# A change to a kernel

A Trainium2 kernel in Tile. Each change is traced through the code before it is run; then its result is given, and at the end why.

## The inputs

From the reference program:

~~~python
D_MODEL = 1024
BATCH = 1
SEQ = 1024
DEPTH = 1
CHUNK = 64
N_META = 16
Q_BLOCK = 128
D_MIX = D_MODEL
FOX_HEADS = 8
FOX_HEAD_DIM = 64
FOX_WIDTH = FOX_HEADS * FOX_HEAD_DIM
HG_HEADS = 4
HG_EXPAND = 128
HG_HEAD_V = (D_MIX - FOX_WIDTH) // HG_HEADS
HG_K = HG_HEADS * HG_EXPAND
HG_V = HG_HEADS * HG_HEAD_V
D_FF = -(-8 * D_MODEL // (3 * 256)) * 256
EPS = 1e-6
MASK_VALUE = -1e30
LOG_F_MIN = -30.0
IN_SIZES = (FOX_WIDTH, FOX_WIDTH, FOX_WIDTH, FOX_HEADS, HG_K, HG_K, HG_V, HG_V)
IN_COLS = sum(IN_SIZES)
kernel_name = "hymba_fox_hgrn2_hybrid_trunk"
_drawn_inputs = setup_inputs
def setup_inputs(seed: int = 0) -> dict:
    key = jax.random.key(seed)
    ks = jax.random.split(key, 14)
    nrm = lambda k, shape, s: jax.random.normal(k, shape, jnp.float32) * s
    return {
        "x": nrm(ks[0], (BATCH, SEQ, D_MODEL), 1.0),
        "meta": nrm(ks[1], (N_META, D_MODEL), 1.0),
        "norm_mix_w": 1.0 + nrm(ks[2], (DEPTH, D_MODEL), 0.02),
        "w_in": nrm(ks[3], (DEPTH, D_MODEL, IN_COLS), D_MODEL ** -0.5),
        "fox_f_bias": 2.0 + nrm(ks[4], (DEPTH, FOX_HEADS), 0.5),
        "hgrn_lb_raw": nrm(ks[5], (DEPTH, HG_K), 1.0),
        "hgrn_norm_w": 1.0 + nrm(ks[6], (DEPTH, HG_HEAD_V), 0.02),
        "w_out": nrm(ks[7], (DEPTH, D_MIX, D_MODEL), D_MIX ** -0.5),
        "norm_ffn_w": 1.0 + nrm(ks[8], (DEPTH, D_MODEL), 0.02),
        "w_ffn_gate": nrm(ks[9], (DEPTH, D_MODEL, D_FF), D_MODEL ** -0.5),
        "w_ffn_up": nrm(ks[10], (DEPTH, D_MODEL, D_FF), D_MODEL ** -0.5),
        "w_ffn_down": nrm(ks[11], (DEPTH, D_FF, D_MODEL), D_FF ** -0.5),
        "norm_final_w": 1.0 + nrm(ks[12], (D_MODEL,), 0.02),
    }
def setup_inputs(seed=0):
    import zlib
    import numpy as np
    out = dict(_drawn_inputs(seed))
    spreads = {}
    factors = {'meta': 3.198,
     'norm_mix_w': 3.728,
     'hgrn_norm_w': 6.38,
     'norm_ffn_w': 12.284,
     'norm_final_w': 8.34}
    for name, (base, spread) in spreads.items():
        noise = np.random.default_rng([zlib.crc32(name.encode()), seed]).standard_normal(out[name].shape)
        drawn = base * np.exp(spread * noise) if base else spread * noise
        out[name] = __import__('jax').numpy.asarray(drawn.astype(out[name].dtype))
    for name, factor in factors.items():
        out[name] = (out[name] * factor).astype(out[name].dtype)
    return out
~~~

## The kernel

This version passes the check below. Parts that the changes do not touch are left out, as marked.

~~~python
import math
from contextlib import ExitStack
import concourse.bass as bass
import concourse.tile as tile
from concourse import mybir
from concourse._compat import with_exitstack
from concourse.masks import make_identity
F32 = mybir.dt.float32
F32R = mybir.dt.float32r
I32 = mybir.dt.int32
AF = mybir.ActivationFunctionType
ALU = mybir.AluOpType
AX = mybir.AxisListType
PSUM = bass.MemoryType.PSUM
DRAM = bass.MemoryType.DRAM
P = 128
D = 1024
KT = D // P
META = 16
SEQ = 1024
L = META + SEQ
SK = L % P
U0 = P - META
UW = U0 + L
UA = P + SEQ // 2
NT = SEQ // P
HEADS = 8
HD = 64
HGH = 4
DFF = 2816
FT = DFF // P
EPS = 1e-6
CUBE = 0.5 ** (1.0 / 3.0)
BIG = 1e30
ECLAMP = 2.0 ** 60
HF_MIN = -41.0
DIRECT = 0
ORDER = (0, 1, 4, 2, 5, 3, 6, 7)
XJ = 0
WTAGS = ("w_hi", "w_lo", "w_st", "w_st")
WARM = 12
LOG_F_MIN = -30.0
C_FQ, C_FK, C_FV, C_FF, C_HQ, C_HF, C_HI, C_HG = 0, 512, 1024, 1536, 1544, 2056, 2568, 3080
def f32(ap):
    return ap.bitcast(F32)
@with_exitstack
def hybrid_trunk(
    ctx: ExitStack,
    tc: tile.TileContext,
    x: bass.AP,
    meta: bass.AP,
    norm_mix_w: bass.AP,
    w_in: bass.AP,
    fox_f_bias: bass.AP,
    hgrn_lb_raw: bass.AP,
    hgrn_norm_w: bass.AP,
    w_out: bass.AP,
    norm_ffn_w: bass.AP,
    w_ffn_gate: bass.AP,
    w_ffn_up: bass.AP,
    w_ffn_down: bass.AP,
    norm_final_w: bass.AP,
    out: bass.AP,
):
    nc = tc.nc
    vec, act, pool, pe, sync = nc.vector, nc.scalar, nc.gpsimd, nc.tensor, nc.sync
    act.preload_act_table_set("natural_log_exp_and_others")
    dram = ctx.enter_context(tc.tile_pool(name="dram", bufs=1, space=DRAM))
    v_dram = dram.tile([NT + 1, P, HEADS, P], F32, name="v_dram")
    hv_dram = dram.tile([NT + 1, P, HGH * P], F32, name="hv_dram")
    nl_dram = dram.tile([HEADS, L], F32, name="nl_dram")
    mix_dram = dram.tile([KT, P, SEQ], F32, name="mix_dram")
    QN = ("A11", "A12", "A22", "S1", "S2", "S3", "S4")
    h_q = {n: [dram.tile([2, P, 512], F32, name=f"{n}_{d}") for d in range((FT // 2 + 1) // 2)] for n in QN}
    h_dram = dram.tile([NT, P, D], F32, name="h_dram")
    left = lambda name, bufs=1: tc.tile_pool(name=name, bufs=bufs, side="left", reuse_waits="tile")
    right = lambda name, bufs=1: tc.tile_pool(name=name, bufs=bufs, side="right", reuse_waits="tile")
    edge = ctx.enter_context(right("edge", 4))
    w2h_pool, norm_pool = right("w2h"), right("norm", 2)
    w2h, npool = w2h_pool.__enter__(), norm_pool.__enter__()
    xm = npool.tile([P, D], F32, name="xt", tag="xt", bufs=3)
    sync.dma_start(out=xm[:META], in_=meta)
    wb = npool.tile([P, D], F32, name="wb", bufs=1)
    sync.dma_start(out=wb, in_=norm_mix_w[0, :].partition_broadcast(P))
    const = ctx.enter_context(left("const"))
    ident = const.tile([P, P], F32, name="ident")
    make_identity(nc, ident)
    zero = const.tile([P, P], F32, name="zero")
    pool.memset(zero, 0.0)
    small = ctx.enter_context(left("small", 4))
    consts = const.tile([P, 2], F32, name="consts")
    pool.memset(consts[:, 0:1], EPS)
    pool.memset(consts[:, 1:2], math.log(CUBE))
    def mean_parts(ss, n, rows):
        b, nb = (edge.tile([P, 1], F32, name=n_, tag=n_)[:rows] for n_ in ("ms_b", "ms_n"))
        vec.tensor_scalar(nb, ss, -1.0 / n, -EPS, ALU.mult, ALU.add)
        vec.tensor_scalar(b, ss, 1.0 / n, EPS, ALU.mult, ALU.add)
        return b, nb
    def rstd(ss, n, rows, width, part=None):
        v = edge.tile([P, 8], F32, name="rs_v", tag="rs_v")[:rows, :width]
        y = small.tile([P, 8], F32, name="rs_y", tag="rs_y")[:rows, :width]
        t = edge.tile([P, 8], F32, name="rs_t", tag="rs_t")[:rows, :width]
        b, nb = part or (consts[:rows, 0:1], -EPS)
        act.activation(y, ss, AF.Ln, bias=b, scale=1.0 / n)
        act.activation(y, y, AF.Exp, bias=consts[:rows, 1:2], scale=-0.5)
        vec.tensor_scalar(v, ss, -1.0 / n, nb, ALU.mult, ALU.add)
        if width == 1:
            vec.scalar_tensor_tensor(t, y, v, y, ALU.mult, ALU.mult)
        else:
            vec.tensor_mul(t, y, y)
            vec.tensor_mul(t, t, v)
        vec.scalar_tensor_tensor(y, t, 3.0 * CUBE * CUBE, y, ALU.add, ALU.mult)
        return y
    w1 = ctx.enter_context(left("w1", 2))
    u_pools = left("uh"), left("ul")
    uh, ul = (p_.__enter__() for p_ in u_pools)
    ua_hi = uh.tile([P, KT, UA], F32R, name="ua_hi", tag="ua_hi")
    ub_hi = [uh.tile([P, KT // 2, UW - UA], F32R, name=f"ub_hi{g}", tag=f"ub_hi{g}") for g in range(2)]
    ua_lo = ul.tile([P, KT, UA], F32R, name="ua_lo", tag="ua_lo")
    ub_lo = ul.tile([P, KT, UW - UA], F32R, name="ub_lo", tag="ub_lo")
    def u_k(k, col, n):
        if col < UA:
            return ua_hi[:, k, col:col + n], ua_lo[:, k, col:col + n]
        c = slice(col - UA, col - UA + n)
        return ub_hi[k // 4][:, k % 4, c], ub_lo[:, k, c]
    def u_half(g, col, n):
        ks = slice(4 * g, 4 * g + 4)
        if col < UA:
            return ua_hi[:, ks, col:col + n], ua_lo[:, ks, col:col + n]
        c = slice(col - UA, col - UA + n)
        return ub_hi[g][:, :, c], ub_lo[:, ks, c]
    psg = ctx.enter_context(tc.tile_pool(name="psg", bufs=2, space=PSUM))
    ps_pool = tc.tile_pool(name="ps", bufs=2, space=PSUM)
    ps = ps_pool.__enter__()
    def bank(tag, bufs=None):
        return (psg if tag in ("g", "o") else ps).tile([P, 512], F32, name=tag, tag=tag, **({"bufs": bufs} if bufs else {}))
    dense = lambda: bank("dense", 3)
    hold = []
    def later(ins):
        for h_ in hold:
            after(ins, h_)
        return ins
    def split(hi, lo, src, engine=None):
        later(act.copy(hi, src))
        return later((engine or vec).tensor_sub(lo, src, f32(hi)))
    def norm_transpose(xt, rows, wb, xn_pool, col, um=None):
        xn = xn_pool.tile([P, D], F32, name="xn", tag="xn")
        junk = xn
        ss = edge.tile([P, 1], F32, name="ss", tag="ss")
        act.activation(junk[:rows], xt[:rows], AF.Square, accum_out=ss[:rows])
        r = rstd(ss[:rows], D, rows, 1)
        vec.scalar_tensor_tensor(xn[:rows], xt[:rows], r, wb[:rows], ALU.mult, ALU.mult)
        for g in range(2):
            pt = bank("tr")
            p3 = pt.rearrange("p (k t) -> p k t", t=P)
            for k in range(4):
                pe.transpose(p3[:, k, :rows], xn[:rows, (4 * g + k) * P:(4 * g + k + 1) * P], ident[:rows, :rows])
            if um is not None:
                hi, lo = (um[:, 4 * g:4 * g + 4, r0:r0 + rows] for r0 in (0, 32))
                vec.tensor_copy(hi, p3[:, :, :rows])
# ... lines 161 to 165 left out
    def load_m(c0, wsrc, engine=None):
        st = w1.tile([P, KT, P], F32, name="w_st", tag="w_st")
        sync.dma_start(out=st, in_=wsrc.rearrange("(k p) c -> p k c", p=P)[:, :, c0:c0 + P])
        hi = w1.tile([P, KT, P], F32R, name="w_hi", tag="w_hi")
        lo = w1.tile([P, KT, P], F32R, name="w_lo", tag="w_lo")
        split(hi, lo, st, engine)
        return hi, lo
    def after(ins, other):
        tc.add_manual_dep(ins.ins, other.ins.name,
                          mybir.DependencyInfo(mybir.DependencyClass.NoSync, mybir.DependencyReason.DATA), reason="order")
    def mm3(o, ah, al, bh, bl, first=True, last=True, skip=False):
        pe.matmul(o, lhsT=ah, rhs=bh, start=first, stop=False, skip_group_check=skip)
        pe.matmul(o, lhsT=ah, rhs=bl, start=False, stop=False, skip_group_check=skip)
        pe.matmul(o, lhsT=al, rhs=bh, start=False, stop=last, skip_group_check=skip)
    def form1(w, c0, n):
        o = dense()
        hi, lo = w
        for k in range(KT):
            mm3(o[:, :n], hi[:, k, :], lo[:, k, :], *u_k(k, U0 + c0, n), k == 0, k == KT - 1)
        return o[:, :n]
    FULL = ((0, 272), (272, 256), (528, 512))
    REAL = ((META, 512), (META + 512, 512))
    def load_w2(pool_, c0, n, name, tags=("w_st",) * 4, between=None, late=None):
        full = [pool_.tile([P, KT, n], F32R, name=name + s_, bufs=1) for s_ in "hl"]
        for j in range(4):
            st = w1.tile([P, 2 * n + (0 if n == 512 else 48)], F32, name="w_st", tag=tags[j])[:, :2 * n]
            st = st.rearrange("p (k c) -> p k c", k=2)
            sync.dma_start(out=st, in_=w_in[0, j * 256:(j + 1) * 256, c0:c0 + n].rearrange("(k p) c -> p k c", p=P))
            if between:
                between(j)
            low = split(*(w[:, 2 * j:2 * j + 2] for w in full), st)
            if late and j == 0:
                after(low, late)
        return full
    def form2(w, col, c0, n, rows=P, v=None):
        o = dense()
        for k in range(KT):
            mm3(o[:rows, :n], *(u_k(k, col, rows) if v is None else (t[:, k, :rows] for t in v)),
                w[0][:, k, c0:c0 + n], w[1][:, k, c0:c0 + n], k == 0, k == KT - 1)
        return o
    def meta_stack(um):
        pool.memset(f32(um), 0.0)
        for r0, s_ in zip((0, 32), (ua_hi, ua_lo)):
            pool.tensor_copy(um[:, :, r0:r0 + META], s_[:, :, U0:U0 + META])
        return um
    def meta_product(um, w, c0, n):
        o = dense()
        for k in range(KT):
            for i in range(2):
                pe.matmul(o[:48, :n], lhsT=um[:, k, :], rhs=w[i][:, k, c0:c0 + n],
                          start=k == 0 and i == 0, stop=k == KT - 1 and i == 1)
        return o
    def meta_out(dst, o, n):
        act.copy(dst, o[:META, :n])
        vec.tensor_add(dst, dst, o[32:48, :n])
    def meta_rows(um, dst, w, c0, n):
        meta_out(dst, meta_product(um, w, c0, n), n)
    TILES = [(NT, META, U0)] + [(t, P, U0 + META + t * P) for t in range(NT)]
    with ExitStack() as norm_ctx:
# ... lines 225 to 227 left out
        def hi_tile(slot, rows, col):
            o = meta_product(um, whi, 0, 512) if slot == NT else form2(whi, col, 0, 512, rows, flips.pop(slot, None))
            def out():
                hvt = npool.tile([P, HGH * P], F32, name="hvt", tag="hvt")
                if slot == NT:
                    meta_out(hvt[:rows], o, 512)
                else:
                    act.copy(hvt, o)
                sync.dma_start(out=hv_dram[slot, :rows], in_=hvt[:rows])
            return out
        xts = {0: xm}
        flips = {}
        def load_x(i):
            xts[i] = npool.tile([P, D], F32, name="xt", tag="xt", bufs=3)
            sync.dma_start(out=xts[i], in_=x[0, TILES[i][0] * P:(TILES[i][0] + 1) * P, :])
        for i, (slot, rows, col) in enumerate(TILES):
            if i == 0:
                wu = bank("o", 1)
                for _ in range(WARM):
                    pe.matmul(wu[:, :P], lhsT=zero, rhs=zero, start=True, stop=True)
            elif i not in xts:
                load_x(i)
            xt = xts[i]
            if slot == NT:
                um = npool.tile([P, KT, P], F32R, name="um", bufs=1)[:, :, :48]
                pool.memset(f32(um), 0.0)
                um_last = norm_transpose(xt, rows, wb, npool, col, um)
                for r0, s_ in zip((0, 32), (ua_hi, ua_lo)):
                    pool.tensor_copy(s_[:, :, U0:U0 + META], um[:, :, r0:r0 + META])
                whi = load_w2(w2h, C_HI, 512, "whi", WTAGS, lambda j: load_x(1) if j == XJ else None, um_last)
                continue
            norm_transpose(xt, rows, wb, npool, col)
            if slot < NT and slot % 2:
                flips[slot] = [npool.tile([P, KT, P], F32R, name=n_, tag=n_) for n_ in ("uf_hi", "uf_lo")]
                for g in range(2):
                    for f, s_ in zip(flips[slot], u_half(g, col, P)):
                        pool.tensor_copy(f[:, 4 * g:4 * g + 4, ::-1], s_)
            if i == 3:
                meta_late()
            evac_ = hi_tile(*TILES[i - 1])
            if i == 1:
                meta_late = evac_
            else:
                evac_()
        hi_tile(*TILES[-1])()
    fbias = const.tile([P, 32], F32, name="fbias")[:, :HEADS]
    sync.dma_start(out=fbias, in_=fox_f_bias[0, :].partition_broadcast(P))
    lbraw = const.tile([P, HGH], F32, name="lbraw")
    sync.dma_start(out=lbraw, in_=hgrn_lb_raw[0, :].rearrange("(h p) -> p h", p=P))
    hnw = const.tile([P, 1], F32, name="hnw")
    sync.dma_start(out=hnw, in_=hgrn_norm_w[0, :].rearrange("(p o) -> p o", o=1))
    lbe = const.tile([P, HGH], F32, name="lbe")
    vec.tensor_sub(lbe, lbraw, lbraw)
    act.activation(lbe, lbe, AF.Exp)
    lbs = const.tile([P, HGH], F32, name="lbs")
    vec.reciprocal(lbs, lbe)
    vec.tensor_mul(lbs, lbs, lbe)
    lb = edge.tile([P, HGH], F32, name="lb", bufs=1)
    vec.tensor_sub(lb, lbs, lbs)
    omlb = edge.tile([P, HGH], F32, name="omlb", bufs=1)
    vec.tensor_scalar(omlb, lb, -1.0, 1.0, ALU.mult, ALU.add)
    lnomlb = edge.tile([P, HGH], F32, name="lnomlb", bufs=1)
    act.activation(lnomlb, omlb, AF.Ln)
    fv_pool = left("fv", 2)
    fv = fv_pool.__enter__()
    hg_pool = right("hg", 2)
    hg = hg_pool.__enter__()
    def keep(t, pattern, base, cm):
        pool.affine_select(out=t, in_=t, pattern=pattern, compare_op=ALU.is_ge, fill=0.0, base=base, channel_multiplier=cm)
    mbase = hg.tile([P, 2, P], F32, name="mbase", bufs=1)
    pool.memset(mbase, 1.0)
    for r, (b0, cm) in enumerate(((0, 1), (127, -1))):
        mb3 = mbase[:, r, :].rearrange("p (a b) -> p a b", b=4)
        keep(mb3, [[4, 32], [1, 4]], -b0, -cm)
        keep(mb3, [[-4, 32], [0, 4]], b0, cm)
    mbase = mbase.bitcast(I32).rearrange("p r t -> p (r t)").unsqueeze(1).to_broadcast([P, 2, 256])
    mlev = {}
    for lev in (4, 8, 16):
        m = hg.tile([P, 256], F32, name=f"mlev{lev}", bufs=1)
        pool.memset(m, 1.0)
        m5 = m.rearrange("p (k r a b) -> p r k a b", k=2, r=2, b=lev)
        for r, (b0, cm) in enumerate(((0, 1), (127, -1))):
            keep(m5[:, r], [[0, 2], [-2 * lev, 64 // lev], [0, lev]], b0, cm)
            keep(m5[:, r], [[0, 2], [2 * lev, 64 // lev], [0, lev]], lev - 1 - b0, -cm)
        mlev[lev] = m.bitcast(I32).rearrange("p (a b) -> p a b", b=lev)
    reset4 = hg.tile([P, 512], F32, name="reset4", bufs=1)
    pool.memset(reset4, 1.0)
    pool.memset(reset4.rearrange("p (a b) -> p a b", b=4)[:, :, 0:1], 0.0)
    kdmT = hg.tile([P, P], F32, name="kdmT", bufs=1)
    pool.memset(kdmT, 0.0)
    def fox_v(wv, z, tiles):
        for slot, rows, col in tiles:
            if slot == NT:
                um = meta_stack(hg.tile([P, 512], F32R, name="um", tag="hX", bufs=3)[:, :KT * 48].rearrange("p (k c) -> p k c", c=48))
                oa, ob = (hg.tile([P, 512], F32, name="vm", tag=tag) for tag in ("ge", "gs"))
# ... lines 323 to 327 left out
            vt = fv.tile([P, HEADS, P], F32R, name="vt", tag="vt", bufs=1)
# ... lines 329 to 332 left out
            sync.dma_start(out=v_dram[slot, :rows], in_=f32(vt[:rows]))
            vec.tensor_add(z[:rows, slot, :], ob[:rows, 256:264], fbias[:rows])
    def fox_gates(z):
        az = fv.tile([P, NT + 1, HEADS], F32, name="az", bufs=1)
        act.activation(az, z, AF.Abs)
        act.activation(az, az, AF.Exp, scale=-1.0)
        act.activation(az, az, AF.Ln, bias=1.0)
        vec.tensor_scalar(z, z, 0.0, None, ALU.min)
        vec.tensor_sub(z, z, az)
        nlT = fv.tile([HEADS, L], F32, name="nlT", tag="wvh", bufs=1)
        for (dst, slots) in ((0, (NT,)), (META, (0, 1, 2, 3)), (META + 512, (4, 5, 6, 7))):
            pt = bank("tr")
            rows = META if slots[0] == NT else P
            for j, s in enumerate(slots):
                pe.transpose(pt[:HEADS, j * P:j * P + rows], z[:rows, s, :], ident[:rows, :rows])
            act.copy(nlT[:, dst:dst + rows * len(slots)], pt[:HEADS, :rows * len(slots)])
        resetg = fv.tile([HEADS, L], F32, name="resetg", tag="wvl", bufs=1)
        pool.memset(resetg, 1.0)
        for g in range(1, 4):
            pool.memset(resetg[:, META + 256 * g:META + 256 * g + 1], 0.0)
        vec.tensor_tensor_scan(nlT, resetg, nlT, 0.0, ALU.mult, ALU.add)
        sync.dma_start(out=nl_dram, in_=nlT)
    def hgrn_proj(h):
        g = hg.tile([P, L], F32, name="hg_g", tag="hg_g")
        nk = hg.tile([P, L], F32, name="hg_n", tag="hg_n")
        pm, kdm = (hg.tile([P, META], F32, name=n_, tag=n_) for n_ in ("pm", "kdm"))
        w = load_m(C_HF + h * P, w_in[0])
        for c0, n in FULL:
            o = form1(w, c0, n)
            xs = hg.tile([P, 512], F32, name="gx", tag="gx", bufs=1)[:, :n]
            e = hg.tile([P, 512], F32, name="ge", tag="ge")[:, :n]
            l = hg.tile([P, 512], F32, name="gs", tag="gs")[:, :n]
            gc = g[:, c0:c0 + n]
            vec.tensor_scalar(xs, o, HF_MIN, None, ALU.max)
            act.activation(e, xs, AF.Exp, scale=-1.0)
            act.activation(l, e, AF.Ln, bias=1.0)
            act.activation(gc, e, AF.Ln, bias=1.0, scale=lb[:, h:h + 1])
            vec.tensor_sub(gc, gc, l)
            vec.tensor_scalar(gc, gc, LOG_F_MIN, None, ALU.max)
            vec.scalar_tensor_tensor(nk[:, c0:c0 + n], xs, lnomlb[:, h:h + 1], l, ALU.subtract, ALU.add)
        qs, sgs = [], []
        for (c, sc, tag, lst) in ((C_HQ, float(P) ** -0.5, "hg_q", qs), (C_HG, 1.0, "hg_s", sgs)):
            w = load_m(c + h * P, w_in[0])
            for c0, n in REAL:
                o = form1(w, c0, n)
                e = hg.tile([P, 512], F32, name="ge", tag="ge")
                s = hg.tile([P, 512], F32, name="gs", tag="gs")
                act.activation(e, o, AF.Exp, scale=-1.0)
                pool.tensor_scalar(e, e, ECLAMP, 0.0, ALU.min, ALU.max)
                act.activation(s, e, AF.Ln, bias=1.0)
                act.activation(s, s, AF.Exp, scale=-1.0)
                q = hg.tile([P, 512], F32, name=tag, tag=tag)
                vec.scalar_tensor_tensor(q, o, sc, s, ALU.mult, ALU.mult)
                lst.append(q)
        return g, nk, qs, sgs, pm, kdm
    def keys(out, R, lev):
        R6 = R.rearrange("p (k r t) -> p r k t", k=2, r=2)
        Z = (out if lev == 1 else out[:, :256])
        for r in range(2):
# ... lines 392 to 399 left out
            if lev > 1:
                Zr = Zr.rearrange("p k (a s b) -> p k a s b", s=2, b=lev)[:, :, :, 0, :]
            act.activation(Zr, src, AF.Exp, scale=-1.0)
    def hgrn_compute(h, g, nk, qs, sgs, pm, kdm):
        hv = hg.tile([P, NT + 1, P], F32, name="hv", tag="hv", bufs=1)
        pool.memset(hv[:, NT, :], 0.0)
        sync.dma_start(out=hv[:META, NT, :], in_=hv_dram[NT, :META, h * P:(h + 1) * P])
        for t0 in (0, 4):
            sync.dma_start(out=hv[:, t0:t0 + 4, :], in_=hv_dram[t0:t0 + 4, :, h * P:(h + 1) * P].rearrange("t p c -> p t c"))
        vec.tensor_tensor_scan(pm, reset4[:, 1:2].to_broadcast([P, META]), g[:, :META], 0.0, ALU.mult, ALU.add)
        vec.tensor_add(kdm, pm, nk[:, :META])
        act.activation(kdm, kdm, AF.Exp, scale=-1.0, bias=pm[:, META - 1:META])
        pt = bank("tr")
        pe.transpose(pt[:META, :P], kdm, ident)
# ... lines 414 to 416 left out
        S = hg.tile([P, P], F32, name="S", tag="S", bufs=3)
        act.copy(S, pt[:, :P])
        for un in range(2):
            col = META + 512 * un
            gu, nu, q = g[:, col:col + 512], nk[:, col:col + 512], qs[un]
            AT = hg.tile([P, 4, P], F32, name="AT", tag="AT")
            pool.memset(AT, 0.0)
            Pt = hg.tile([P, 512], F32, name="hP", tag="hP")
            vec.tensor_tensor_scan(Pt, reset4, gu, 0.0, ALU.mult, ALU.add)
            R = hg.tile([P, 512], F32, name="hR", tag="hR")
            E = hg.tile([P, 512], F32, name="hE", tag="hE")
            X = hg.tile([P, 512], F32, name="hX", tag="hX", bufs=3)
            Y = hg.tile([P, 512], F32, name="hY", tag="hY", bufs=1)
# ... lines 430 to 459 left out
            for lev in (4, 8, 16, 32, 64):
                nb = 256 // lev
                P4 = Pt.rearrange("p (a s b) -> p a s b", s=2, b=lev)
                R4 = R.rearrange("p (a s b) -> p a s b", s=2, b=lev)
                q4 = q.rearrange("p (a s b) -> p a s b", s=2, b=lev)
                X = hg.tile([P, 512], F32, name="hX", tag="hX", bufs=3)
                Xq = X[:, 256:].rearrange("p (a b) -> p a b", b=lev)
                act.activation(Xq, P4[:, :, 1, :], AF.Exp)
                keys(X, R, lev)
                vec.tensor_sub(R4[:, :, 0, :], R4[:, :, 0, :], P4[:, :, 1, lev - 1:lev].to_broadcast([P, nb, lev]))
                vec.tensor_add(P4[:, :, 1, :], P4[:, :, 1, :], P4[:, :, 0, lev - 1:lev].to_broadcast([P, nb, lev]))
                late = vec.tensor_mul(Xq, Xq, q4[:, :, 1, :])
                if pending is not None:
                    gram(*pending, late)
                pending = (lev, X)
            kd = hg.tile([P, 512], F32, name="hX", tag="hX", bufs=3)
            keys(kd, R, 1)
            act.activation(Pt, Pt, AF.Exp)
            qd = hg.tile([P, 512], F32, name="hY", tag="hY", bufs=1)
# ... lines 479 to 483 left out
            kdT = hg.tile([P, 512], F32, name="hE", tag="hE")
# ... lines 485 to 489 left out
            for c in range(4):
# ... lines 491 to 493 left out
                Sn = hg.tile([P, P], F32, name="S", tag="S", bufs=3)
                vec.scalar_tensor_tensor(Sn, S, Pt[:, c * P + P - 1:c * P + P], sb[:, c * P:(c + 1) * P], ALU.mult, ALU.add)
                S = Sn
            y = hg.tile([P, 512], F32, name="hE", tag="hE")
            ss = small.tile([P, 4], F32, name="oss", tag="oss")
            for c in range(4):
                act.activation(y[:, c * P:(c + 1) * P], ob[:, c * P:(c + 1) * P], AF.Square, accum_out=ss[:, c:c + 1])
            r = rstd(ss, P, P, 4)
            for c in range(4):
                act.activation(y[:, c * P:(c + 1) * P], ob[:, c * P:(c + 1) * P], AF.Copy, scale=r[:, c:c + 1])
            pt = bank("tr")
            for c in range(4):
                pe.transpose(pt[:, c * P:(c + 1) * P], y[:, c * P:(c + 1) * P], ident)
            zt = hg.tile([P, 512], F32, name="hX", tag="hX", bufs=3)
            vec.scalar_tensor_tensor(zt, pt, hnw[:, 0:1], sgs[un], ALU.mult, ALU.mult)
            sync.dma_start(out=mix_dram[4 + h, :, 512 * un:512 * un + 512], in_=zt)
    def fox_proj(p, fxk):
        QA, KS = [], []
        for j in range(2):
            QA.append(fxk.tile([P, SEQ], F32R, name=f"QA{j}", tag=f"QA{j}"))
            KS.append(fxk.tile([P, L + j * 96], F32R, name=f"KS{j}", tag=f"KS{j}")[:, :L])
        wk, wq = (load_m(c + p * P, w_in[0], pool if p else None) for c in (C_FK, C_FQ))
        lanes = [(0, slice(0, 64), slice(64, 128)), (1, slice(64, 128), slice(0, 64))]
        def keys(i):
            c0, n = FULL[i]
            o = form1(wk, c0, n)
            for j, a, b in lanes:
                act.copy(KS[j][a, c0:c0 + n], o[a])
                vec.tensor_sub(KS[j][b, c0:c0 + n], o[a], f32(KS[j][a, c0:c0 + n]))
        def queries(i):
            c0, n = REAL[i]
            o = form1(wq, c0, n)
            q = slice(c0 - META, c0 - META + n)
            for j, a, b in lanes:
                act.activation(QA[j][a, q], o[a], AF.Copy, scale=-0.125)
                vec.scalar_tensor_tensor(QA[j][b, q], o[a], -0.125, f32(QA[j][a, q]), ALU.mult, ALU.subtract)
        keys(0)
        queries(0)
        return KS, QA, lambda: (keys(1), keys(2), queries(1))
    def v_load(p, j, pool_):
        h = 2 * p + j
        vt = pool_.tile([P, NT + 1, P], F32R, name=f"v{j}", tag=f"v{j}", bufs=1)
        sync.dma_start(out=f32(vt[:, :NT, :]), in_=v_dram[:NT, :, h, :].rearrange("t p c -> p t c"))
        pool.memset(f32(vt[:, NT, :]), 0.0)
        for r0 in (0, 32):
            sync.dma_start(out=f32(vt[r0:r0 + META, NT, :]), in_=v_dram[NT, :META, h, :])
        return vt
    def gate_load(p, j, pool_):
        h = 2 * p + j
        nl = pool_.tile([P, L + 16], F32, name=f"nl{j}", tag=f"nl{j}", bufs=1 if p == 0 else 2)[:, :L]
        sync.dma_start(out=nl, in_=nl_dram[h, :].partition_broadcast(P))
        tg = small.tile([P, 4], F32, name=f"tg{j}", tag=f"tg{j}", bufs=2)
        vec.tensor_scalar(tg[:, 0:4], nl[:, META + 255::256], -1.0, None, ALU.mult)
        return nl, tg
    CHUNKS = {144: (256,), 272: (272,), 400: (400,), 528: (256, 272), 656: (384, 272), 784: (384, 400), 912: (512, 400), 1040: (384, 384, 272)}
    def fox_group(p, j, g, KS, QA, vt, nl, tg, rr, t):
        QB = fx.tile([P, 256 + SK], F32R, name="QB", tag="QB")[:, :256]
# ... lines 551 to 553 left out
        rs = small.tile([P, 2], F32, name="rs", tag="rs")
        Ss = []
        for ii in range(2):
            i = 2 * g + ii
            n = META + P * (i + 1)
            dm = fx.tile([P, P + SK], F32, name="dm", tag="dm")[:, :P]
            pool.affine_select(out=dm, in_=nl[:, n - P:n], pattern=[[-1, P]], compare_op=ALU.is_ge, fill=BIG, base=0, channel_multiplier=1)
            S = fx.tile([P, L], F32, name="S_", tag="S_", bufs=4)
            mx = small.tile([P, 4], F32, name="mx", tag="mx")
            c0, prev, m = 0, 3e38, 0
            for w in CHUNKS[n]:
# ... lines 565 to 567 left out
                e = min(c0 + w, n - P)
                for a, b, bias in ((c0, e, nl[:, c0:e]), (n - P, n, dm)):
                    if b > c0 + w:
                        continue
                    vec.tensor_tensor_reduce(out=S[:, a:b], in0=sc[:, a - c0:b - c0], in1=bias, scale=1.0, scalar=prev,
                                             op0=ALU.add, op1=ALU.min, accum_out=mx[:, m:m + 1])
                    prev = mx[:, m:m + 1]
                    m += 1
                c0 += w
            act.activation(S[:, :n], S[:, :n], AF.Exp, scale=-1.0, bias=prev, accum_out=rs[:, ii:ii + 1])
            Ss.append(S)
        vec.reciprocal(rr[:, :, j], rs)
        ob = bank("o", 1)
        def pv_meta():
            pt = bank("tr")
            for ii in range(2):
                pe.transpose(pt[:META, ii * P:(ii + 1) * P], Ss[ii][:, 0:META], ident)
            m = mzs[(j + g) % 2]
            act.copy(m[0:META], pt[:META, :256])
            return ((NT, m, 0),), vec.tensor_sub(m[32:48], pt[:META, :256], f32(m[0:META]))
        def pv_pair(b):
# ... lines 589 to 595 left out
            hi = fx.tile([P, 512], F32R, name="PH", tag="PH", bufs=3)
            lo = fx.tile([P, 512], F32R, name="PL", tag="PL", bufs=3)
# ... lines 598 to 601 left out
        def pv_mm(parts, _, late):
            for i, (blk, r, q0) in enumerate(parts):
                m = pe.matmul(ob[:, q0:256], lhsT=vt[:, blk, :], rhs=r[:, q0:256], start=blk == NT, stop=blk == 2 * g + 1 and i == 3)
                if i == 0 and late is not None:
                    after(m, late)
        pend = pv_meta()
# ... lines 608 to 615 left out
        if g < 3:
            w = META + 256 * (g + 1)
            pool.tensor_scalar(nl[:, :w], nl[:, :w], 1.0, tg[:, g:g + 1], ALU.mult, ALU.add)
    def fox_compute(p, KS, QA, rest, vs=None, gts=None, extra=None):
        vts = [(vs or {}).get(j) or v_load(p, j, fx) for j in range(2)]
        gts = gts or [gate_load(p, j, fx) for j in range(2)]
        for g in range(4):
            mixp = fx.tile([P, 256], F32, name="mixp", tag="mixp")
            rr = small.tile([P, 2, 2], F32, name="rr", tag="rr")
            for j in range(2):
                fox_group(p, j, g, KS[j], QA[j], vts[j], *gts[j], rr, mixp)
            rw = fx.tile([P, 2, P], F32, name="rw", tag="rw", bufs=1)
# ... lines 628 to 639 left out
    z = fv.tile([P, NT + 1, HEADS], F32, name="z", bufs=1)
# ... lines 641 to 657 left out
    mzs = [fx.tile([P, 256], F32R, name=f"mz{i}", bufs=1) for i in range(2)]
# ... lines 659 to 670 left out
        def __init__(self, **tags):
            self.tags = {tag: list(places) for tag, places in tags.items()}
        def tile(self, shape, dtype, name, tag):
            places = self.tags[tag]
            places.append(places.pop(0))
            wide, i = places[-1]
            t = wides[wide][:, i, :]
            return t if len(shape) == 2 else t.rearrange("p (k c) -> p k c", c=shape[2])
# ... lines 679 to 682 left out
    def open_wide():
        for p_, n, dtype, tag in ((uh, 5, F32, "ua_hi"), (uh, 2, F32, "ub_hi0"), (uh, 2, F32R, "ub_hi1"),
                                  (ul, 5, F32R, "ua_lo"), (ul, 4, F32R, "ub_lo")):
            wides[tag] = p_.tile([P, n, D], dtype, name=f"wide_{tag}", tag=tag)
    def load_wo(k, homes):
        st = w1.tile([P, D], F32, name="w_st", tag="w_st")
        sync.dma_start(out=st, in_=w_out[0, k * P:(k + 1) * P, :])
        hi, lo = (woe.tile([P, D], F32R, name=f"wo{n_}{k}", tag=home) if home else wo.tile([P, D], F32R, f"wo{n_}{k}", "wo")
                  for n_, home in zip("hl", homes))
        act.copy(hi, st)
        for hs in (slice(0, 512), slice(512, 1024)):
            vec.tensor_sub(lo[:, hs], st[:, hs], f32(hi[:, hs]))
        wos[k] = (hi, lo)
    def half_parts(ts):
        mt, mh, ml = (woe.tile([P, KT, P], d, name=f"half_{i}", tag=f"e{i}") for i, d in enumerate((F32, F32R, F32R)))
        for i, t in enumerate(ts):
            a = slice(4 * i, 4 * i + 4)
            sync.dma_start(out=mt[:, a, :], in_=mix_dram[4:8, :, t * P:(t + 1) * P].rearrange("k p c -> p k c"))
            split(mh[:, a, :], ml[:, a, :], mt[:, a, :])
            early[t] = [(mh[:, 4 * i + k, :], ml[:, 4 * i + k, :]) for k in range(4)]
    def out_half(ts):
        for t in ts:
            halves[t] = op.tile([P, D], F32, "h2", "h2")
            for hs in (slice(0, 512), slice(512, 1024)):
                o = dense()
                for k, (mh, ml) in enumerate(early[t]):
                    mm3(o, mh, ml, wos[4 + k][0][:, hs], wos[4 + k][1][:, hs], k == 0, k == 3)
                act.copy(halves[t][:, hs], o)
    def after_group(g):
        if g == 0:
            open_wide()
            for k in (6, 7):
                load_wo(k, (None, None))
        if g == 1:
            out_half(ORDER[:2])
            for k, homes in enumerate(((None, None), (None, None), (None, "e0"), ("e1", "e2"))):
                load_wo(k, homes)
# ... lines 720 to 726 left out
    def block(pool_, name):
        blocks[name] = (pool_.tile([P, 4, 512], F32R, name=f"{name}_hi"), pool_.tile([P, 4, 512], F32R, name=f"{name}_lo"))
    def put(name, t, src):
        c = slice(t * P, (t + 1) * P)
        return split(blocks[name][0][:, :, c], blocks[name][1][:, :, c], src)
    u2a_pool = right("u2a")
    u2a = u2a_pool.__enter__()
    for name in ("B11", "B21", "B22", "T2", "T3"):
        block(u2a, name)
    wb2 = op.tile([P, D], F32, "wb2", "wb2")
    sync.dma_start(out=wb2, in_=norm_ffn_w[0, :].partition_broadcast(P))
    def out_proj(t):
        ts_ = slice(t * P, (t + 1) * P)
        mt = op.tile([P, KT, P], F32, "mt", "mt")
        mh = op.tile([P, KT, P], F32R, "mh", "mh")
        ml = op.tile([P, KT, P], F32R, "ml", "ml")
        half = halves.pop(t, None)
        for a, b in ((4, 8), (0, 3), (3, 4))[0 if half is None else 1:]:
            sync.dma_start(out=mt[:, a:b, :], in_=mix_dram[a:b, :, ts_].rearrange("k p c -> p k c"))
            split(mh[:, a:b, :], ml[:, a:b, :], mt[:, a:b, :])
        ht = op.tile([P, D], F32, "ht", "ht")
        sync.dma_start(out=ht, in_=x[0, ts_, :])
        os_ = (dense(), dense())
        order = (4, 5, 6, 7, 0, 1, 2, 3) if half is None else (0, 1, 2, 3)
        for ks in (order[:-1], order[-1:]):
            for i in range(2):
                hs = slice(512 * i, 512 * i + 512)
                for k in ks:
                    mm3(os_[i], mh[:, k, :], ml[:, k, :], wos[k][0][:, hs], wos[k][1][:, hs], k == order[0], k == 3)
        if half is not None:
            vec.tensor_add(ht, ht, half)
        for i in range(2):
            hs = slice(512 * i, 512 * i + 512)
            vec.tensor_add(ht[:, hs], ht[:, hs], os_[i])
        sync.dma_start(out=h_dram[t], in_=ht)
        return ht
    def norm2(t, ht=None):
        return norm2_rest(norm2_first(t, ht))
    def norm2_first(t, ht=None, keep_psum=False):
        if ht is None:
            ht = op.tile([P, D], F32, "h2", "h2")
            sync.dma_start(out=ht, in_=h_dram[t])
        s = op.tile([P, KT, P], F32, "sT", "ht" if t == 7 else "sT")
        junk = s.rearrange("p k c -> p (k c)")
        ss = small.tile([P, 2], F32, name="ss2", tag="ss2")
        for half in range(2):
            hs = slice(512 * half, 512 * half + 512)
            act.activation(junk[:, hs], ht[:, hs], AF.Square, accum_out=ss[:, half:half + 1])
        r = rstd(ss[:, 1:2], D, P, 1, mean_parts(ss[:, 0:1], D, P))
        xn = op.tile([P, D], F32, "xn", "h2")
        for hs in (slice(0, 512), slice(512, 1024)):
            last = vec.scalar_tensor_tensor(xn[:, hs], ht[:, hs], r, wb2[:, hs], ALU.mult, ALU.mult)
        return xn, s, keep_psum, last
    def norm2_rest(first):
        xn, s, keep_psum, _ = first
        pts = []
        for g in range(2):
            pt = bank("tr")
            for k in range(4):
                pe.transpose(pt[:, k * P:(k + 1) * P], xn[:, (4 * g + k) * P:(4 * g + k + 1) * P], ident)
            pts.append(pt.rearrange("p (k t) -> p k t", t=P))
            if not keep_psum:
                act.copy(s[:, 4 * g:4 * g + 4, :], pts[-1])
        return (s, pts) if keep_psum else s
    def pair(t, s1, ta, pts=None):
        c = slice(t * P, (t + 1) * P)
        b11, b21 = ([f32(b[:, :, c]) for b in blocks[n]] for n in ("B11", "B21"))
        b12, b22 = s1[:, :4, :], s1[:, 4:, :]
        t1, t2 = ta[:, :4, :], ta[:, 4:, :]
        sub = vec.tensor_sub
        p12, p22 = (b12, b22) if pts is None else pts
        sub(t1, p12, b11[0])
        sub(t1, t1, b11[1])
        if pts is not None:
            act.copy(b22, p22)
        sub(t2, p22, t1)
        put("T2", t, t2)
        sub(b12, b22, p12)
        done = put("T3", t, b12)
        put("B22", t, b22)
        sub(t2, t2, b21[0])
        sub(t2, t2, b21[1])
        return done
    def ffn_src(wsrc, m):
        return wsrc[0].rearrange("(k p) c -> p k c", p=P)[:, :, m * P:(m + 1) * P]
    def ffn_raw(m, st0=None):
        sts = []
        for wsrc in (w_ffn_gate, w_ffn_up):
            st = st0 if st0 is not None and not sts else w1.tile([P, KT, P], F32, name="w_st", tag="w_st")
            sync.dma_start(out=st, in_=ffn_src(wsrc, m))
            sts.append(st)
        return sts
    def gate_parts(hi, lo):
        return [[(hi[:, k, :], lo[:, k, :]) for k in range(j, j + 4)] for j in (0, 4)]
    def ffn_load(m):
        sts = ffn_raw(m)
        hi, lo = [w1.tile([P, KT, P], F32R, name=n_, tag=n_) for n_ in ("w_hi", "w_lo")]
        split(hi, lo, sts[0])
        return gate_parts(hi, lo), sts
    def ffn_sums(sts):
        A11, A12, A21, A22 = (t[:, j:j + 4, :].rearrange("p k c -> p (k c)") for t in sts for j in (0, 4))
        S1, S2, S3, S4 = (fw.tile([P, 512], F32, name="sS", tag="sS", bufs=4) for _ in range(4))
        vec.tensor_add(S1, A21, A22)
        vec.tensor_sub(S2, S1, A11)
        vec.tensor_sub(S3, A11, A21)
        vec.tensor_sub(S4, A12, S2)
        parts = [[fw.tile([P, 512], F32R, name=n_, tag=n_, bufs=5) for n_ in ("bh", "bl")] for _ in range(5)]
        return parts, (S2, S3, S1, S4, A22)
    def ffn_splits(sums, which):
        for i in which:
            split(*sums[0][i], sums[1][i])
    def ffn_parts(gate, sums):
        return gate + [[(h_[:, k * P:(k + 1) * P], l_[:, k * P:(k + 1) * P]) for k in range(4)] for h_, l_ in sums[0]]
    def ffn_prep(m):
        gate, sts = ffn_load(m)
        sums = ffn_sums(sts)
        ffn_splits(sums, range(5))
        return ffn_parts(gate, sums)
    def product(o, a, name, cont=False):
        bh, bl = blocks[name]
        for k in range(4):
            mm3(o, a[k][0], a[k][1], bh[:, k, :], bl[:, k, :], not cont and k == 0, k == 3, cont)
    def first_product(a):
        c11 = bank("g")
        product(c11, a, "B11")
        p1 = fw.tile([P, 512], F32, name="p1", tag="p1", bufs=2)
        act.copy(p1, c11)
        return c11, p1
    tas = [None] * 4
    hts = {ORDER[0]: out_proj(ORDER[0])}
    for i, t in enumerate(ORDER):
# ... lines 858 to 867 left out
        if t < 6:
            tas[t - 4] = w1.tile([P, KT, P], F32, name=f"ta{t}", tag=("w_hi", "w_lo")[t - 4])
# ... lines 870 to 878 left out
    tas[2:] = (op.tile([P, KT, P], F32, "ta", tag) for tag in ("h2", "wb2"))
    spare = [op.tile([P, KT, P], F32R, n_, n_) for n_ in ("mh", "ml")]
    raw1 = ffn_raw(1, op.tile([P, KT, P], F32, "mt", "mt"))
    split(*spare, raw1[0])
    gates = [loaded[0], gate_parts(*spare)]
    sums = [ffn_sums(loaded[1])]
    ffn_splits(sums[0], (4,))
    firsts = [first_product(g_[0]) for g_ in gates]
    product(firsts[0][0], gates[0][1], "B21", True)
# ... lines 888 to 891 left out
    t3 = pair(3, s7, tas[3], p7s)
    ffn_splits(sums[0], range(4))
    hold.append(t3)
    for j, name in ((0, "T1"), (4, "T4")):
        for t in range(4):
            put(name, t, tas[t][:, j:j + 4, :])
    hold.clear()
    sums.append(ffn_sums(raw1))
    ffn_splits(sums[1], range(5))
    u_pools[0].__exit__(None, None, None)
    ps_pool.__exit__(None, None, None)
    ps2 = ctx.enter_context(tc.tile_pool(name="ps2", bufs=5, space=PSUM))
    fw2 = ctx.enter_context(left("fw2", 2))
    def bank2():
        return ps2.tile([P, 512], F32, name="pb", tag="pb")
    def tmp(tag):
        return fw2.tile([P, 512], F32, name=tag, tag=tag)
    def gate_up(m, prep, first=None):
        A11, A12, S2, S3, S1, S4, A22 = prep
        u3, c22, g0 = (tmp(t) for t in ("u3", "c22", "g0"))
        c11, p1 = first or first_product(A11)
        p6 = bank2()
        product(p6, S2, "T2")
        vec.tensor_add(p1, p1, p6)
        if first is None:
            product(c11, A12, "B21", True)
        p7 = bank2()
# ... lines 919 to 934 left out
    def h_store(name, i, t):
        sync.dma_start(out=h_q[name][i // 2][i % 2], in_=t)
# ... lines 937 to 950 left out
    for m in range(FT):
        if m < 2:
            gate_up(m, ffn_parts(gates[m], sums[m]), firsts[m])
        else:
            gate_up(m, ffn_prep(m))
    tc.keep_in_program_order(act.preload_act_table_set("natural_log_exp_and_others"))
    ND = (FT // 2 + 1) // 2
    DN = [2] * (ND - 1) + [FT // 2 - 2 * (ND - 1)]
    w_q = w_ffn_down[0].rearrange("(i r p) c -> r p i c", r=2, p=P)
    slots = {}
    def w_load(t, n, d):
        r, c = int(n[1]) - 1, int(n[2]) - 1
        sync.dma_start(out=t, in_=w_q[r, :, 2 * d:2 * d + DN[d], 512 * c:512 * c + 512])
    def where(d, pool_):
        return (dk, "x") if d in (2, ND - 1) else (pool_, "")
    def stage_a(n, d):
        c = DN[d]
        st = fw2.tile([P, c, 512], F32, name="h_st", tag="h_st")
        sync.dma_start(out=st, in_=h_q[n][d][:c].rearrange("i p c -> p i c"))
        pool_, x_ = where(d, fw2)
        hi = pool_.tile([P, c, 512], F32R, name="h_hi", tag="h_hi" + x_)
        lo = pool_.tile([P, c, 512], F32R, name="h_lo", tag="h_lo" + x_)
        split(hi, lo, st)
        return hi, lo
    def stage_b(n, d):
        c = DN[d]
        st = slots.get((n, d))
        if st is None:
            st = w1.tile([P, c, 512], F32, name="w_st", tag="w_st")
            w_load(st, n, d)
        pool_, x_ = where(d, w1)
        hi = pool_.tile([P, c, 512], F32R, name="w_hi", tag="w_hi" + x_)
        lo = pool_.tile([P, c, 512], F32R, name="w_lo", tag="w_lo" + x_)
        split(hi, lo, st)
        return hi, lo
    pa = [bank2(), bank2(), bank2(), bank("g")]
    pb = [bank2(), bank2(), bank("g"), bank("o", 1)]
    PROD = [("A11", "B11", pa), ("A12", "B21", pb), ("S4", "B22", pa), ("S1", "T1", pb),
# ... lines 989 to 991 left out
    def stage(j):
        if j < len(items):
            p, d = items[j]
            staged[j] = (stage_a(PROD[p][0], d), stage_b(PROD[p][1], d))
    def mults(j, ts=range(4)):
        p, d = items[j]
        (ah, al), (bh, bl) = staged[j]
        o = PROD[p][2]
        for k in range(DN[d]):
            for t in ts:
                c = slice(t * P, (t + 1) * P)
                mm3(o[t], ah[:, k, c], al[:, k, c], bh[:, k, :], bl[:, k, :],
                    d == 0 and k == 0, d == ND - 1 and k == DN[d] - 1)
    AHEAD = 2
# ... lines 1006 to 1010 left out
    def slot(n, d, tag):
        slots[n, d] = dk.tile([P, DN[d], 512], F32, name=f"{n}_{d}", tag=f"{tag}_{d}")
        return slots[n, d]
    def fetch(n, d):
        w_load(slot(n, d, n), n, d)
    def t1(d):
        vec.tensor_sub(slot("T1", d, "T1"), slots["B12", d], slots["B11", d])
    def t2(d):
        slots["T2", d] = slots["B11", d]
        vec.tensor_sub(slots["T2", d], slots["B22", d], slots["T1", d])
    def t3(d):
        slots["T3", d] = slots["B12", d]
        vec.tensor_sub(slots["T3", d], slots["B22", d], slots["B12", d])
    def t4(d):
        slots["T4", d] = slots["B21", d]
        vec.tensor_sub(slots["T4", d], slots["T2", d], slots["B21", d])
    us = [fw2.tile([P, 512], F32, name=f"u_{t}", tag=("u3", "c22")[t % 2]) for t in range(4)]
    rs = [None] * 8
    def rows(t, tag):
        rs[t] = dk.tile([P, D], F32, name=f"r{t}", tag=tag)
        sync.dma_start(out=rs[t], in_=h_dram[t])
    n0, n1 = slice(0, 512), slice(512, 1024)
    def add(o, x, op_=None):
        (op_ or vec.tensor_add)(o, o, x)
    def evac(p, t):
        a, b, r0, r1, u_ = pa[t], pb[t], rs[t], rs[t + 4], us[t]
        if p == 0:
            act.copy(u_, a)
            add(r0[:, n0], a)
        elif p == 1:
            add(r0[:, n0], b)
        elif p == 2:
            add(r0[:, n1], a)
        elif p == 3:
            add(r0[:, n1], b)
            add(r1[:, n1], b)
        elif p == 4:
            add(u_, a)
            add(r0[:, n1], u_)
        elif p == 5:
            add(u_, b)
            add(r1[:, n1], u_)
            add(r1[:, n0], u_)
        else:
            add(r1[:, n0], a, vec.tensor_sub)
    parts, sums = {}, {}
    def final_half(t, n):
        y, ss = parts.get(t) or (dk.tile([P, D], F32, name="y", tag=f"B1{1 + t // 4}_{t % 4}"), small.tile([P, 2], F32, name="ss3", tag="ss3", bufs=8))
        parts[t] = (y, ss)
        i = 0 if n is n0 else 1
        junk = fw2.tile([P, 512], F32, name="junk", tag="g0")
        act.activation(junk, rs[t][:, n], AF.Square, accum_out=ss[:, i:i + 1])
        vec.tensor_mul(y[:, n], rs[t][:, n], wb3[:, n])
        if t in sums:
            sums[t] = ss[:, i:i + 1], sums[t]
        else:
            sums[t] = mean_parts(ss[:, i:i + 1], D, P)
    def final(t):
        y = parts[t][0]
        last, part = sums[t]
        r = rstd(last, D, P, 1, part)
        o_ = out[0, t * P:(t + 1) * P, :]
        if t < NT - 1:
            if t == NT - 2:
                vec.tensor_scalar(y, y, r, None, ALU.mult)
            else:
                act.mul(y, y, r)
            sync.dma_start(out=o_, in_=y)
            return
        vec.tensor_scalar(y[:, 384:], y[:, 384:], r, None, ALU.mult)
        sync.dma_start(out=o_[:, 384:], in_=y[:, 384:])
        act.mul(y[:, :384], y[:, :384], r)
        act.dma_start(out=o_[:, :384], in_=y[:, :384])
    work = {}
    def at(j, f, *args):
        work.setdefault(j, []).append((f, args))
    def each(j, f):
        for t in range(4):
            at(j + t, f, t)
    for d in range(ND):
        at(max(d - 2, 0) if d > 1 else 8 + d, fetch, "B11", d)
        at(2 + d, fetch, "B21", d)
        at(8 + d, fetch, "B22", d)
        at(10 + d, fetch, "B12", d)
        at(15 + d, t1, d)
        at(18 + d, t2, d)
        at(24 + d, t3, d)
        at(30 + d, t4, d)
    for p in range(6):
        each(ND * (p + 1), lambda t, p=p: evac(p, t))
    each(3, lambda t: rows(t, f"r{t}"))
    each(22, lambda t: rows(t + 4, f"T1_{t}"))
    each(31, lambda t: final_half(t, n0))
    each(31, lambda t: final_half(t, n1))
    each(32, final)
    each(36, lambda t: final_half(t + 4, n1))
    for j in range(len(items)):
        p, d = items[j]
        if j + AHEAD not in staged:
            stage(j + AHEAD)
        for f, args in work.get(j, ()):
            f(*args)
        if j == 29:
            wb3 = dk.tile([P, D], F32, name="wb3", tag="B11_4")
# ... lines 1115 to 1129 left out
_INS = ["x", "meta", "norm_mix_w", "w_in", "fox_f_bias", "hgrn_lb_raw", "hgrn_norm_w", "w_out",
        "norm_ffn_w", "w_ffn_gate", "w_ffn_up", "w_ffn_down", "norm_final_w"]
def kernel(**inputs):
# ... lines 1133 to 1138 left out
    for name in _INS:
        a = _np.ascontiguousarray(inputs[name])
        arrays[f"in_{name}_dram"] = a
        args.append(nc.dram_tensor(f"in_{name}_dram", a.shape, mybir.dt.from_np(a.dtype), kind="ExternalInput").ap())
    args.append(nc.dram_tensor("out_0_dram", (1, SEQ, D), F32, kind="ExternalOutput").ap())
# ... lines 1144 to 1148 left out
~~~

## The check

Each version is built for the chip and then run in the instruction-level simulator with its race detector on. The run must end, and the outputs must be finite and agree with the reference within bounds. A version can fail by a data race, a semaphore race, a deadlock, NaN or inf, wrong values, a read of memory that it has not written, or a refusal by the build. The simulator fills memory that was never written with NaN and refuses most reads of bytes that still belong to an earlier tile. Tile gives a tile its slot at its first write; tiles of one tag take their slots in the order in which the code first writes them, while other ready work may be reordered; a deadlock over slots is found when the kernel is built. The race detector takes semaphore waits and drains, with what follows from them, as order. Queue order serves between TensorE's matmuls and transposes, except in the row-tile case below; on another engine it does not order a compute instruction's write after an earlier compute instruction's read, whatever the distance. It also counts as data races, when nothing orders them, two engines on one PSUM bank and 32-partition quadrant, reads included; two matmuls from different row tiles of one tiling mode into one bank and quadrant; and two Pool instructions in which different Q7 cores both read or both write the same 16 partitions, the cores being counted from each operand's start partition. A wait on an engine's compute instruction covers its earlier compute instructions. Most reads of SBUF or PSUM bytes last written under another tensor's name are refused, padding included.

## Change 1, to the kernel above

~~~diff
--- before.py
+++ after.py
@@ -88,11 +88,13 @@
     zero = const.tile([P, P], F32, name="zero")
     pool.memset(zero, 0.0)
     small = ctx.enter_context(left("small", 4))
-    consts = const.tile([P, 2], F32, name="consts")
+    columns = const.tile([P, 32], F32, name="columns")
+    consts = columns[:, 16:18]
     pool.memset(consts[:, 0:1], EPS)
     pool.memset(consts[:, 1:2], math.log(CUBE))
     def mean_parts(ss, n, rows):
-        b, nb = (edge.tile([P, 1], F32, name=n_, tag=n_)[:rows] for n_ in ("ms_b", "ms_n"))
+        m = edge.tile([P, 8], F32, name="rs_v", tag="rs_v")
+        b, nb = m[:rows, 0:1], m[:rows, 1:2]
         vec.tensor_scalar(nb, ss, -1.0 / n, -EPS, ALU.mult, ALU.add)
         vec.tensor_scalar(b, ss, 1.0 / n, EPS, ALU.mult, ALU.add)
         return b, nb
@@ -270,7 +272,7 @@
             else:
                 evac_()
         hi_tile(*TILES[-1])()
-    fbias = const.tile([P, 32], F32, name="fbias")[:, :HEADS]
+    fbias = columns[:, :HEADS]
     sync.dma_start(out=fbias, in_=fox_f_bias[0, :].partition_broadcast(P))
     lbraw = const.tile([P, HGH], F32, name="lbraw")
     sync.dma_start(out=lbraw, in_=hgrn_lb_raw[0, :].rearrange("(h p) -> p h", p=P))
~~~

### Trace

1. The diff, hunk by hunk.
 - `consts` stops being a `[P, 2]` tile. It becomes `columns[:, 16:18]` of a new `[P, 32]` F32 tile in `const`, at bytes 64 to 71 of a 128-byte row.
 - `mean_parts` drops tags `ms_b` and `ms_n` in `edge`. It takes one `[P, 8]` tile under tag `rs_v`, with `b` in column 0 and `nb` in column 1.
 - `fbias` stops being a tile of its own and becomes `columns[:, :HEADS]`, bytes 0 to 31.

2. Who writes `columns` before each read? Two Pool memsets write columns 16 and 17. `rstd` reads them as `consts[:rows, 0:1]` and `consts[:rows, 1:2]`. The `fbias` DMA writes columns 0 to 7, and `fox_v` reads exactly `fbias[:rows]`. Columns 8 to 15 and 18 to 31 are neither written nor read in the printed code. The name is the same for writers and readers, and the byte ranges are disjoint.

3. Could the `fbias` DMA disturb the constants while ScalarE reads them? Its destination is 32 bytes per partition and ends 32 bytes before byte 64. Even if the dependency tracking joined both views, that would only add a wait. `const` is never recycled, so no slot is involved.

4. Are the operands legal? `b` is a `[P, 1]` SBUF bias and `nb` a `[P, 1]` SBUF scalar, both fp32 and starting at partition 0. The offsets are multiples of 4 bytes. `columns` replaces two small tiles, and two `edge` tags vanish, so space does not grow.

5. How many slots does tag `rs_v` have? `edge = ctx.enter_context(right("edge", 4))` gives four, and neither allocation overrides `bufs`. `rstd` takes `v` from that same tag. `vec.tensor_scalar(v, ss, -1.0 / n, nb, ALU.mult, ALU.add)` is the first write of `v` and also reads `nb`, now a column of the `mean_parts` tile m. Thus m cannot be released before that instruction, and `v` needs another slot in order to run.

6. `norm2_first`: `mean_parts` is evaluated as an argument, then `rstd` runs. The write order is m, v, m, v, each m being used by the next v. The third pair takes slots 0 and 1, whose readers are earlier instructions. With a few norms in flight this closes.

7. The final norm, first rows. `ND = (11 + 1) // 2 = 6`. `each(31, ...)` registers both halves of row t at j = 31 + t, and `each(32, final)` registers final(t) at 32 + t, after the halves at that j.
 - j=31: m0 in slot 0.
 - j=32: m1 in slot 1, then v0 in slot 2, which reads m0.
 - j=33: m2 in slot 3, then v1 in slot 0, free after v0's instruction.
 - j=34: m3 and v2 find slots free: m1's after v1's instruction, v0's after its last reader.
 - j=35: v3 finds a slot free, since m2 was last read by v2's instruction.
 These rows never hold more than two unconsumed m tiles at a `v`.

8. Final norm, rows 4 to 7. `each(36, lambda t: final_half(t + 4, n1))` runs at j = 36 to 39. For each such t, `t in sums` is false if this is its first half, so `mean_parts` runs. The writes are m4, m5, m6, m7, filling all four slots. No printed `final` falls at these j.

9. When can final(4) come? It needs the n0 half of row 4, completed by the last case of `evac`, `add(r1[:, n0], a, vec.tensor_sub)`, which uses product 6. `for p in range(6)` schedules only products 0 to 5, so the last evacuation and the finals of rows 4 to 7 lie in the omitted tail. By the schedule constants, product 6 occupies j = 36 to 41 with six stages. Its sum is therefore complete after m7 has been written.

10. Can v4 get a slot? It is the next first write after m4 to m7, in code order. The oldest slot holds m4. Releasing m4 needs all its readers, including the `tensor_scalar` that reads `nb` of m4 and writes v4. That instruction waits for its own completion. The other slots hold m5 to m7, whose readers are in final(5) to final(7), each with a `v` later in the same tag order. The cycle closes. Formerly `ms_b` and `ms_n` held four tiles each and `rs_v` was separate, so four pending rows fitted.

11. Could the hidden tail avoid it? It would have to finish product 6 for row 4 before j=39 registers m7, against the printed `DN`, `ND` and staging scheme. The lines are left out, but that is unlikely.

12. Weighing: the `columns` merge closes. The `rs_v` merge needs five live tiles where four exist, on every schedule that keeps the tag's order. The forecast is a slot deadlock found while the kernel is built.

Verdict before the run: it deadlocks (chance of passing: 5 in 100).

### Result

The version deadlocked.

~~~text
DeadlockException: Deadlock detected!
Tile rs_v_12569 (needed by I-12574, InstTensorScalarPtr from kernel.py::108) is waiting for a slot of tag 'rs_v' (without tag= or offset=, a tile's tag is its name) of pool 'edge' (bufs=4); all of that tag's slots are held by rs_v_12390, rs_v_12435, rs_v_12480, rs_v_12525.
If the tiles on a line above must be live at the same time, raise bufs= for their tag or give some of them another tag.
  line 1146, in kernel: with _tile.TileContext(nc) as tc:
~~~

## Trying a fix

Steps 8 and 10 found it. `rs_v_12569` is the `v` that line 108 first writes; the four holders are the pending `mean_parts` tiles of rows 4 to 7. The repair gives `m` its own tag, four slots as before, so `v` no longer queues behind them.

~~~diff
--- before.py
+++ after.py
@@ -94,5 +94,5 @@
     pool.memset(consts[:, 1:2], math.log(CUBE))
     def mean_parts(ss, n, rows):
-        m = edge.tile([P, 8], F32, name="rs_v", tag="rs_v")
+        m = edge.tile([P, 2], F32, name="ms_bn", tag="ms_bn")
         b, nb = m[:rows, 0:1], m[:rows, 1:2]
         vec.tensor_scalar(nb, ss, -1.0 / n, -EPS, ALU.mult, ALU.add)
~~~

Four pending rows fit four `ms_bn` slots, as they fitted `ms_b` and `ms_n`, and `rs_v` again holds only `v`. The two columns stay in one tile, so `edge` has one tag fewer than the original kernel and needs no more space. The merged `columns` tile has disjoint written ranges. A hidden fault there, after the build, is the remaining risk, and it looks small. Chance of passing: 94 in 100.

The patched version passed the check.

The pass confirms that a separate tag for `m` removes the slot deadlock; the patched version was not run on a chip. The patch cures the fault and gives up only the sharing of `rs_v`: `b` and `nb` still lie in one tile and `columns` stays merged. That the holders belong to rows 4 to 7 is likely, not read from the message, which gives only a tag and a number for each holder; when those rows finish rests on left-out lines.

## Why change 1 failed

The deciding rule comes from the check's description: a tile gets its slot at its first write, and tiles of one tag are first written in code order. So a tile that is read by the first write of another tile of its tag stays held until that other tile has a slot. Once such tiles fill every slot, none can be freed.

Before the change, `ms_b` and `ms_n` had four slots each, apart from `rs_v`, so the four pending rows never took a slot that `v` needed.

On a chip. The build stops while the instructions are being ordered, so no program exists and nothing reaches a chip.

The trace in hindsight. The forecast was right, and by the real cause: steps 5, 8 and 10 decide it, and they hold. Recounted: ND = 6, the four calls at j = 36 to 39, product 6 at j = 36 to 41 if the left-out `items` takes the products in turn, and the early rows of step 7 never with more than two waiting `m` tiles. Steps 9 and 11 rested on the left-out tail; the message settles that the tail does not avoid the deadlock, though not where its finals stand. Step 12's "on every schedule" therefore also rests on that tail. The `columns` merge of steps 2 to 4 is kept by the patched version, so that it is harmless here is settled for the simulator.

To carry over. When a value that outlives a call is moved onto a tag shared with its consumer's output, count the values pending at once plus that output against the tag's `bufs`, over the whole order of the work and not only in the immediate call.
